# A change to a kernel

A Trainium2 kernel in raw Bass. Each change is traced through the code before it is run; then its result is given, and at the end why.

## The inputs

From the reference program:

~~~python
D_MODEL = 1024
BATCH = 1
SEQ = 2048
DEPTH = 2
CHUNK = 64
N_META = 16
Q_BLOCK = 128
N_MIXERS = 2
MLA_HEADS = 16
QK_NOPE = 64
QK_ROPE = 32
V_HEAD = 64
Q_LORA = 384
KV_LORA = 256
MLA_WIDTH = MLA_HEADS * V_HEAD
MLA_IN = Q_LORA + KV_LORA + QK_ROPE + MLA_WIDTH
ROPE_BASE = 10000.0
CONV_WIDTH = D_MODEL
CONV_K = 3
CONV_IN = 4 * CONV_WIDTH
DN_ALPHA = (2 * DEPTH) ** 0.25
DN_BETA = (8 * DEPTH) ** -0.25
N_MLA_LAYERS = (DEPTH + 1) // 2
N_CONV_LAYERS = DEPTH // 2
LN_EPS = 1e-5
RMS_EPS = 1e-6
NEG_INF = -1e30
kernel_name = 'chunked_mla_shortconv_deepnorm_trunk'
_drawn_inputs = setup_inputs
def setup_inputs(seed: int = 0) -> dict:
    key = jax.random.key(seed)
    ks = jax.random.split(key, 20)
    f32 = jnp.float32
    nrm = lambda k, shape, s: jax.random.normal(k, shape, f32) * s
    x = nrm(ks[0], (BATCH, SEQ, D_MODEL), 1.0)
    offset = jax.random.randint(ks[1], (BATCH, 1), 0, 8, dtype=jnp.int32) * CHUNK
    positions = (offset + jnp.arange(SEQ, dtype=jnp.int32)[None, :]).astype(jnp.int32)
    meta_tokens = nrm(ks[2], (N_META, D_MODEL), 1.0)
    ln_g = 1.0 + nrm(ks[3], (DEPTH, D_MODEL), 0.02)
    ln_b = nrm(ks[4], (DEPTH, D_MODEL), 0.02)
    mla_w_in = nrm(ks[5], (N_MLA_LAYERS, D_MODEL, MLA_IN), D_MODEL ** -0.5)
    mla_q_norm_g = 1.0 + nrm(ks[6], (N_MLA_LAYERS, Q_LORA), 0.02)
    mla_w_uq = nrm(ks[7], (N_MLA_LAYERS, Q_LORA, MLA_HEADS * (QK_NOPE + QK_ROPE)), Q_LORA ** -0.5)
    mla_kv_norm_g = 1.0 + nrm(ks[8], (N_MLA_LAYERS, KV_LORA), 0.02)
    mla_w_uk = nrm(ks[9], (N_MLA_LAYERS, KV_LORA, MLA_HEADS * QK_NOPE), KV_LORA ** -0.5)
    mla_w_uv = nrm(ks[10], (N_MLA_LAYERS, KV_LORA, MLA_HEADS * V_HEAD), KV_LORA ** -0.5 * DN_BETA)
    mla_w_o = nrm(ks[11], (N_MLA_LAYERS, MLA_WIDTH, D_MODEL), MLA_WIDTH ** -0.5 * DN_BETA)
    conv_w_in = nrm(ks[12], (N_CONV_LAYERS, D_MODEL, CONV_IN), D_MODEL ** -0.5)
    conv_w = nrm(ks[13], (N_CONV_LAYERS, CONV_K, CONV_WIDTH), CONV_K ** -0.5)
    conv_w_out = nrm(ks[14], (N_CONV_LAYERS, CONV_WIDTH, D_MODEL), CONV_WIDTH ** -0.5 * DN_BETA)
    return {'x': x, 'positions': positions, 'meta_tokens': meta_tokens,
            'ln_g': ln_g, 'ln_b': ln_b,
            'mla_w_in': mla_w_in, 'mla_q_norm_g': mla_q_norm_g, 'mla_w_uq': mla_w_uq,
            'mla_kv_norm_g': mla_kv_norm_g, 'mla_w_uk': mla_w_uk, 'mla_w_uv': mla_w_uv,
            'mla_w_o': mla_w_o,
            'conv_w_in': conv_w_in, 'conv_w': conv_w, 'conv_w_out': conv_w_out}
def setup_inputs(seed=0):
    import zlib
    import numpy as np
    out = dict(_drawn_inputs(seed))
    spreads = {}
    factors = {'meta_tokens': 8.0,
     'mla_w_in': 5.577,
     'mla_q_norm_g': 8.0,
     'mla_w_uq': 6.371,
     'mla_kv_norm_g': 8.0,
     'mla_w_uk': 6.791,
     'mla_w_uv': 5.574,
     'mla_w_o': 5.581}
    for name, (base, spread) in spreads.items():
        noise = np.random.default_rng([zlib.crc32(name.encode()), seed]).standard_normal(out[name].shape)
        drawn = base * np.exp(spread * noise) if base else spread * noise
        out[name] = __import__('jax').numpy.asarray(drawn.astype(out[name].dtype))
    for name, factor in factors.items():
        out[name] = (out[name] * factor).astype(out[name].dtype)
    return out
~~~

## The kernel

This version passes the check below. Parts that the changes do not touch are left out, as marked.

~~~python
import concourse.bass as bass
import numpy as np
from concourse import mybir
from collections import namedtuple
from contextlib import ExitStack
F32 = mybir.dt.float32
F32R = mybir.dt.float32r
I32 = mybir.dt.int32
ALU = mybir.AluOpType
ACT = mybir.ActivationFunctionType
AX = mybir.AxisListType.X
P = 128
D = 1024
KD = D // P
SEQ, META = 2048, 16
T = SEQ + META
PAD = P - META
TP = T + PAD
HEADS, NOPE, ROPE, VH = 16, 64, 32, 64
PAIRS = HEADS // 2
QL, KVL = 384, 256
KQ, KKV = QL // P, KVL // P
# ... lines 23 to 27 left out
HALF = 512
NT = SEQ // P
# ... lines 30 to 35 left out
def split_matmul(nc, out, w_hi, w_lo, x_hi, x_lo, start, stop):
    nc.tensor.matmul(out, w_hi, x_hi, start=start, stop=False)
    nc.tensor.matmul(out, w_hi, x_lo, start=False, stop=False)
    return nc.tensor.matmul(out, w_lo, x_hi, start=False, stop=stop)
# ... lines 40 to 43 left out
CA = 258
# ... lines 45 to 61 left out
OUTS = [(kind, g) + o for kind, g in STEPS_P if kind != "p" for o in outputs_of(kind, g)]
# ... lines 63 to 65 left out
STAGE = 8
def stage_slots():
    slot, stores, after, at = [], [0] * STAGE, [], 0
    last, queries_stored = [None] * STAGE, []
# ... lines 70 to 92 left out
    last, loads, free, value = [-1] * 4, [0] * 4, [], []
# ... lines 94 to 111 left out
def load_queries(sp, raw, h, queries, semaphore, parts=range(3)):
# ... lines 113 to 117 left out
def load_values(sp, raw_v, h, v_d, semaphore, parts=range(3)):
    cols = slice(h * VH, h * VH + VH)
# ... lines 120 to 126 left out
def stage_p(nc, own, dram):
    x_a, w_x, w_uk, w_uv, w_uq, pos, constants, ident_d, k_d, kr_d, v_d, queries, z_d, sines_d = dram
    wx_hi, wx_lo, region, rot, stage = own.big_hi, own.big_lo, own.region, own.rot, own.stage
    work, small, w_raw = own.work, own.small, own.w_raw
    stored = own.stored
    with ExitStack() as ctx:
        sb = lambda n, s, d=F32: ctx.enter_context(nc.sbuf_tensor(n, s, d))
        sem = lambda n: ctx.enter_context(nc.semaphore(n))
        x_raw = own.x_raw.rearrange("p (k t) -> p k t", t=CA)
        x_hi, x_lo = sb("p_x_hi", [P, 2, KD, CA], F32R), sb("p_x_lo", [P, 2, KD, CA], F32R)
        means, consts = own.means, own.consts
        g_sb, rc = consts[:, 0:KKV + KQ], consts[:, KKV + KQ:]
        banks = ctx.enter_context(nc.psum_tensor("p_banks", [P, 8, HALF], F32))
# ... lines 140 to 144 left out
        k_hi, k_lo, q_hi, q_lo = first_parts(own)
# ... lines 146 to 412 left out
        def _(pe):
# ... lines 414 to 444 left out
            def make(r):
# ... lines 446 to 466 left out
                else:
                    w = W_SLOT[6 + m]
                    for k in range(KD):
                        last = split_matmul(nc, bank, wx_hi[:, w, k * P:k * P + P], wx_lo[:, w, k * P:k * P + P],
# ... lines 471 to 494 left out
        def _(dve):
# ... lines 496 to 540 left out
            def normalise(g):
                n, first = tiles_of(g), 0 if g < NCA else KKV
                for j in range(n):
                    last = nc.vector.scalar_tensor_tensor(craw[:, j, :], craw[:, j, :], g_sb[:, first + j:first + j + 1], rt, ALU.mult, ALU.mult)
# ... lines 545 to 548 left out
            def take(r):
                dve.wait_ge(made, r + 1)
                stage_free(dve, r)
                if OUTS[r][2] == "r":
                    for table, to in ((0, stage_of(r)), (64, sines_of(r))):
                        for part in (0, 64):
                            last = nc.vector.tensor_tensor(to[part:part + 64], bank_of(r)[part:part + 64], rot[table:table + 64, chunk_cols(OUTS[r][1])], ALU.mult)
# ... lines 556 to 558 left out
            def split_half(g, n):
                dve.wait_ge(xh_done, 2 * g + n + 1)
                part = slice(4 * n, 4 * n + 4)
                ins = nc.vector.tensor_tensor(x_lo[:, g, part], x_raw[:, part, :], x_hi[:, g, part].bitcast(F32), ALU.subtract)
# ... lines 563 to 597 left out
            for kind, g in STEPS_P:
# ... lines 599 to 684 left out
                if chain:
                    latent(g + 1)
# ... lines 687 to 695 stand in the diff
    sizes = [T, 2 * KQ * CA, 6 * CA, 4 * HALF, KD * CA, STAGE * CA]
    arena = ground[:, 0:sum(sizes)]
    rot, work, small, w_raw, x_raw, stage = (arena[:, sum(sizes[:n]):sum(sizes[:n + 1])] for n in range(6))
    raw_v = work[:, 0:(NT + 1) * VH]
    o_b, o_t = (arena[:, at:at + 2 * P + META] for at in (T + (NT + 1) * VH, T + (NT + 1) * VH + 2 * P + META))
    p = arena[:, sum(sizes) - PSLOTS * HALF:].rearrange("p (a b) -> p a b", b=HALF)
# ... lines 702 to 709 stand in the diff
UNITS = len(UNIT_CHUNKS)
RING, MAXCH = 5, 5
# ... lines 712 to 742 left out
SCORES = [(h, u, j, x) for h in range(HEADS) for u in range(UNITS) for j in unit_tiles(u) for x in range(chunk_count(u, j))]
SCORE_AT = {s: n for n, s in enumerate(SCORES)}
PRODUCTS = [(h, u, x) for h in range(HEADS) for u in range(UNITS) for x in range(len(UNIT_CHUNKS[u]))]
TURNED = [(SCORE_AT[h, u, j, x], g) for g, (h, u, x) in enumerate(PRODUCTS) for j in unit_tiles(u) if x < chunk_count(u, j)]
# ... lines 747 to 750 left out
PER_HEAD = len(SCORES) // HEADS
# ... lines 752 to 754 left out
def steps(order):
# ... lines 756 to 758 left out
    last = [letter for letter, late in zip(order, lagging) if late]
    out = []
    for letter in first + list(order) * (HEADS - 1) + last:
# ... lines 762 to 766 left out
WO_PIECES = KD
SUMS_BEFORE = 5
LAST_SUMS_AT = len(TURNED) - 2
GATE = T // 4
FIRST_STAGED = (PSLOTS * HALF - STAGE * CA) // HALF
def stage_b(nc, own, dram):
    k_d, v_d, queries, z_d, w_o, o_d, r_d, g_d = dram
    ident, wo_hi, wo_lo, raw, raw_v, p, o_b, o_t = own.ident, own.big_hi, own.big_lo, own.rot, own.raw_v, own.p, own.o_b, own.o_t
    stored = own.stored
    k_hi, k_lo, q_hi, q_lo = first_parts(own)
    raw_w = own.work[:, 0:D]
    with ExitStack() as ctx:
        sb = lambda n, s, d=F32: ctx.enter_context(nc.sbuf_tensor(n, s, d))
        sem = lambda n: ctx.enter_context(nc.semaphore(n))
        v = sb("b_v", [P, 2, NT + 1, 2 * VH], F32R)
        pt_hi, pt_lo = sb("b_pt_hi", [P, 2, 8 * P], F32R), sb("b_pt_lo", [P, 2, 8 * P], F32R)
        sizes = [2 * MAXCH, 8, 2 * (NT + 1) * MAXCH, 2 * (NT + 1), 1]
        cmax, nmax, csum, r_sb, zero = (own.small_b[:, sum(sizes[:i]):sum(sizes[:i + 1])] for i in range(5))
        cmax, r_sb = (a.rearrange("p (a b) -> p a b", a=2) for a in (cmax, r_sb))
        csum = csum.rearrange("p (a b c) -> p a b c", a=2, c=MAXCH)
        banks = ctx.enter_context(nc.psum_tensor("b_ring", [P, RING, HALF], F32))
        tb = ctx.enter_context(nc.psum_tensor("b_transposed", [P, 2, 4, P], F32))
        ob = ctx.enter_context(nc.psum_tensor("b_o_ps", [P, HALF], F32))
        raw_in, raw_v_in = sem("b_raw_in"), sem("b_raw_v_in")
        zero_set, tb_set = sem("b_zero_set"), sem("b_tb_set")
        first_hi, first_split, hi_done = sem("b_first_hi"), sem("b_first_split"), sem("b_hi_done")
        keys_loaded = lambda h: 64 * (h - 1) + 16
        queries_loaded = lambda h: 64 * h
        k_split, q_split, v_split, wo_split = sem("b_k_split"), sem("b_q_split"), sem("b_v_split"), sem("b_wo_split")
        scores, m_done, exps = sem("b_scores"), sem("b_m_done"), sem("b_exps")
        t_done, pt_hi_done, pt_split, pv_done = sem("b_t_done"), sem("b_pt_hi_done"), sem("b_pt_split"), sem("b_pv_done")
# ... lines 798 to 808 stand in the diff
            w = unit_width(u)
            return pt[:, g % 2, 0:blocks * w].rearrange("p (c q) -> p c q", q=w)
        raw_gate = raw[:, :].rearrange("p (a t) -> p a t", t=GATE)
        gate_cols = lambda m: slice(m % 4 * GATE, m % 4 * GATE + GATE)
        @block.sync
        def _(sp):
            def next_keys(h):
                if h:
                    sp.wait_ge(q_split, h)
                if h >= 3:
                    sp.wait_ge(gate_out, 16 * (2 * h - 4))
                sp.dma_start(raw[0:64, :], k_d[(h + 1) // 2, 64 * ((h + 1) % 2):64 * ((h + 1) % 2) + 64, :]).then_inc(raw_in, 16)
            def next_queries(h, parts):
                sp.wait_ge(k_split, h + 1)
                load_queries(sp, raw, h + 1, queries, raw_in, parts)
            def next_values(h, parts):
# ... lines 825 to 831 left out
            def next_weights(h):
                sp.wait_ge(v_split, h + 1)
                sp.dma_start(raw_w, w_o[h]).then_inc(raw_v_in, 16)
            def output(n):
                h, u = n // UNITS, n % UNITS
                sp.wait_ge(o_done, n + 1)
                rows = o_d[h // 2, 64 * (h % 2):64 * (h % 2) + 64, :]
                t0 = META + 2 * P * u
                sp.dma_start(rows[:, t0:t0 + 2 * P], o_t[half(n), 0:2 * P]).then_inc(o_out[n % 2], 16)
                if u == 0:
                    sp.dma_start(rows[:, 0:META], o_t[half(n), 2 * P:]).then_inc(o_out[n % 2], 16)
            def sums(h):
                sp.wait_ge(r_done, h + 1)
                sp.dma_start(r_d[h:h + 1, META:T].rearrange("a (j p) -> p (a j)", p=P), r_sb[:, h % 2, 0:NT], allow_slow_non_contiguous=True).then_inc(r_out, 16)
                sp.dma_start(r_d[h:h + 1, 0:META].rearrange("a p -> p a"), r_sb[0:META, h % 2, NT:], allow_slow_non_contiguous=True).then_inc(r_out, 16)
            def last_sums():
                sp.wait_ge(r_copied, 1)
                sp.dma_start(r_d[HEADS - 1:HEADS, META:T].rearrange("a (j p) -> (a j) p", p=P), r_t[0:NT, :]).then_inc(r_out, 16)
# ... lines 850 to 856 stand in the diff
                sp.dma_start(own.meta[:, META_LAST], o_d[KD - 1, :, 0:META]).then_inc(own.meta_in, 16)
            def meta_sums():
                sp.wait_ge(r_out, 32 * HEADS)
                for e in range(2):
                    sp.dma_start(own.meta[64 * e:64 * e + 64, META_SUMS], r_d[HEADS - 2 + e:HEADS - 1 + e, 0:META].to_broadcast([64, META])).then_inc(own.meta_in, 16)
            def ungated(m):
                pair = m // 4
                if m == 0:
                    for s in range(STAGE):
                        sp.wait_ge(stored[s], STORED[s])
                if m % 4 == 0:
                    sp.wait_ge(r_out, 32 * (2 * pair + 2))
                    sp.wait_ge(o_out[0], 16 * same_parity((2 * pair + 2) * UNITS - 2))
                    sp.wait_ge(o_out[1], 16 * same_parity((2 * pair + 2) * UNITS - 1))
                if m:
                    sp.wait_ge(gate_out, 16 * m)
# ... lines 873 to 967 left out
        def _(act):
            act.wait_ge(sums_set, 4)
            for letter, n in SCALAR_STEPS:
                if letter == "E":
                    if n == RING:
                        nc.scalar.activation(v[:, 0, 1:, 0:VH], raw_v_blocks[:, 1:], ACT.Copy).then_inc(first_hi, 1)
                        nc.scalar.activation(v[0:META, 0, 0, 0:VH], raw_v_blocks[0:META, 0], ACT.Copy).then_inc(first_hi, 1)
                    h, u, j, x = SCORES[n]
# ... lines 976 to 979 left out
                    if n == FIRST_STAGED:
                        for s in range(STAGE):
                            act.wait_ge(stored[s], STORED[s])
                    if n >= PSLOTS:
                        act.wait_ge(t_done, TURNED_AT[n - PSLOTS] + 1)
                    nc.scalar.activation(p[0:rows, n % PSLOTS, 0:w], banks[0:rows, n % RING, 0:w], ACT.Exp,
                                         bias=nmax[0:rows, tile % 8:tile % 8 + 1],
                                         accum_out=csum[0:rows, h % 2, j, x:x + 1]).then_inc(exps, 1)
                elif letter == "H":
# ... lines 989 to 994 stand in the diff
                    act.wait_ge(t_done, n + 1)
                    if g >= 2:
                        act.wait_ge(pv_done, g - 1)
                    nc.scalar.activation(turned(pt_hi, g, u, nb)[:, :, tile_columns(u, j)], tb[:, n % 2, 0:nb, 0:rows], ACT.Copy).then_inc(pt_hi_done, 1)
                else:
                    w = unit_width(n)
                    act.wait_ge(pv_done, UNIT_ENDS[n] + 1)
# ... lines 1002 to 1007 stand in the diff
                    if n and n % PER_HEAD == 0:
                        pe.wait_ge(q_split, h)
                    if n >= RING:
                        pe.wait_ge(exps, n - RING + 1)
# ... lines 1012 to 1014 left out
                    split_matmul(nc, banks[0:rows, n % RING, 0:w], q_hi[:, h % 2, t0:t0 + rows], q_lo[:, h % 2, t0:t0 + rows],
                                 k_hi[:, h % 2, k0:k0 + w], k_lo[:, h % 2, k0:k0 + w], True, True).then_inc(scores, 1)
                elif letter == "T":
                    if n == LAST_SUMS_AT:
                        pe.wait_ge(r_done, HEADS)
                        nc.tensor.transpose(banks[0:NT + 1, 0, 0:P], r_sb[:, (HEADS - 1) % 2, :], ident[:, :]).then_inc(r_turned, 1)
                    if n == 0:
                        pe.wait_ge(tb_set, 1)
                    s, _ = TURNED[n]
                    _, u, j, x = SCORES[s]
                    rows = tile_tokens(j)[1]
                    pe.wait_ge(exps, s + 1)
# ... lines 1027 to 1029 left out
                    for c, (_, keys, _) in enumerate(tile_blocks(u, j, x)):
                        last = nc.tensor.transpose(tb[0:keys, n % 2, c, 0:rows], p[0:rows, s % PSLOTS, col:col + keys], ident[0:rows, 0:rows])
# ... lines 1032 to 1037 stand in the diff
                            pe.wait_ge(first_split, 2)
                        else:
# ... lines 1040 to 1043 left out
                    part_of = lambda c: slice(P if n in UNIT_ENDS and c == len(blocks) - 1 else 0,
                                              2 * P + META if blocks[c][1] == META and u == 0 else 2 * P)
                    pe.wait_ge(pt_hi_done, LAST_TURNED[n] + 1)
                    for c, (k0, keys, vb) in enumerate(blocks):
                        nc.tensor.matmul(ob[:, part_of(c)], v[:, h % 2, vb, :], turned(pt_hi, n, u, len(blocks))[:, c, part_of(c)],
                                         start=(x == 0 and c == 0), stop=False)
                    pe.wait_ge(pt_split, LAST_TURNED[n] + 1)
                    for c, (k0, keys, vb) in enumerate(blocks):
# ... lines 1052 to 1057 stand in the diff
            def then(ins):
# ... lines 1059 to 1064 stand in the diff
                    dve.wait_ge(r_out, 32 * (h - 1))
                nc.vector.reduce_sum(r_sb[:, h % 2, 0:NT], csum[:, h % 2, 0:NT, :], axis=AX)
                then(nc.vector.reduce_sum(r_sb[:, h % 2, NT:], csum[:, h % 2, NT:, 0:1], axis=AX))
                nc.vector.reciprocal(r_sb[:, h % 2, :], r_sb[:, h % 2, :]).then_inc(r_done, 1)
            for letter, n in VECTOR_STEPS:
                if letter == "M":
                    if n == RING:
                        nc.vector.memset(tb[:, :, :, :], 0.0).then_inc(tb_set, 1)
                    if n == RING + 3:
                        dve.wait_ge(first_hi, 2)
                        nc.vector.tensor_tensor(v[:, 0, 1:, VH:], raw_v_blocks[:, 1:], v[:, 0, 1:, 0:VH].bitcast(F32), ALU.subtract).then_inc(first_split, 1)
                        nc.vector.tensor_tensor(v[0:META, 0, 0, VH:], raw_v_blocks[0:META, 0], v[0:META, 0, 0, 0:VH].bitcast(F32), ALU.subtract).then_inc(first_split, 1)
                    h, u, j, x = SCORES[n]
                    if n % PER_HEAD == RING + 3 and h:
                        inverse_sums(h - 1)
                    rows, w, chunks = tile_tokens(j)[1], sum(b[1] for b in tile_blocks(u, j, x)), chunk_count(u, j)
                    tile, bank = TILE_NUMBER[h, u, j], banks[:, n % RING]
                    dve.wait_ge(scores, n + 1)
# ... lines 1083 to 1085 left out
                    ins = nc.vector.tensor_reduce(top, bank[0:rows, 0:w], AX, ALU.max, negate=(chunks == 1))
                    if chunks == 1:
                        ins.then_inc(m_done, 1)
                    elif x == chunks - 1:
                        then(ins)
# ... lines 1091 to 1096 stand in the diff
                    _, u, j, x = SCORES[s]
                    nb, rows = len(tile_blocks(u, j, x)), tile_tokens(j)[1]
                    hi, lo = (turned(pt, g, u, nb)[:, :, tile_columns(u, j)] for pt in (pt_hi, pt_lo))
                    dve.wait_ge(pt_hi_done, n + 1)
                    nc.vector.tensor_tensor(lo, tb[:, n % 2, 0:nb, 0:rows], hi.bitcast(F32), ALU.subtract).then_inc(pt_split, 1)
                else:
                    w = unit_width(n)
                    dve.wait_ge(o_copied, n + 1)
                    if n >= 2:
                        dve.wait_ge(o_out[n % 2], 16 * same_parity(n - 2))
                    nc.vector.tensor_tensor(o_t[half(n), 0:w], ob[0:64, 0:w], o_b[half(n), 0:w], ALU.add).then_inc(o_done, 1)
NTC = TP // P
def half_stats(nc, y, stats, half):
    nc.vector.bn_stats(stats[:, 6 * half:6 * half + 6], y[:, half * HALF:half * HALF + HALF])
# ... lines 1111 to 1124 left out
LAG_C = 1
LAST_C = NTC - 1
WD = 344
# ... lines 1128 to 1133 left out
KH = KD // 2
# ... lines 1135 to 1166 left out
SPLIT_BEHIND = {5: range(0, 3), 6: range(3, 4), 2: range(4, 7), 7: range(7, 10), 4: range(10, 12), 3: range(12, 16)}
def add_matmul(nc, out, w_hi, w_lo, x_hi, x_lo, start, stop):
# ... lines 1169 to 1175 stand in the diff
        sb = lambda n, s, d=F32: ctx.enter_context(nc.sbuf_tensor(n, s, d))
        sem = lambda n: ctx.enter_context(nc.semaphore(n))
# ... lines 1178 to 1180 left out
        small, tiles = sb("c_small", [P, 9 * P]), sb("c_tiles", [P, 6 * D])
        ht_all, gb_all, stats = sb("c_ht", [P, 2 * KD * P]), sb("c_ln", [P, 2 * D]), sb("c_stats", [P, 2, 24])
        cu, taps = sb("d_cu", [P, 2 * WD]), sb("d_taps", [P, 3 * KD])
        gt_hi, gt_lo = (part(gt, n * 2 * KD * P, 2 * KD * P).rearrange("p (a k t) -> p a k t", a=2, t=P) for n in range(2))
        g_in = g_tiles[:, :].bitcast(F32).rearrange("p (a k t) -> p a k t", a=3, t=P)
        last_in, z_in, r_in = (part(small, n * 3 * P, 3 * P).rearrange("p (a t) -> p a t", t=P) for n in range(3))
        rows, y = ([part(tiles, (2 * i + n) * D, D) for i in range(3)] for n in range(2))
        ht, gb_ln = ht_all[:, :].rearrange("p (a k t) -> p a k t", a=2, t=P), gb_all[:, :].rearrange("p (a c) -> p a c", c=D)
        h_raw = part(ground, 0, KD * 2 * WD).rearrange("p (k t) -> p k t", t=2 * WD)
        h_sum = part(ground, KD * 2 * WD, 3 * KH * WD).rearrange("p (s k t) -> p s k t", s=3, t=WD)
        as_pair = lambda a: a.rearrange("p (g k c) -> p g k c", g=2, k=2)
        w_raw = [as_pair(part(ground, KD * 2 * WD + 3 * KH * WD, 4 * KH * P)), as_pair(part(tiles, 0, 2 * D))]
        w_sum = [a.rearrange("p (s c) -> p s c", s=4) for a in (part(tiles, 4 * D, 2 * D), gb_all[:, :])]
        u = part(small, 0, 3 * WD).rearrange("p (a t) -> p a t", t=WD)
        gate_b, s = part(tiles, 2 * D, 2 * WD), part(tiles, 2 * D + 2 * WD, 2 * WD)
        y_d = part(ht_all, 0, 2 * DSTEP).rearrange("p (a t) -> p a t", t=DSTEP)
        w_places = {m: (big, 2 * n * KH * P) for n, m in enumerate(FIRST_USE[:6])}
        w_places[FIRST_USE[6]] = (gt, 2 * KH * WD)
        w_hi, w_lo = ({m: part(a, at + n * KH * P, KH * P) for m, (a, at) in w_places.items()} for n in range(2))
        places = {1: (rows_first, 0), 5: (rows_first, 2 * KH * WD), 4: (gt, 0), 6: (g_tiles, 0)}
        places.update({m: (big, at) for m, (at, done) in BIG_ROWS.items()})
        h_hi, h_lo = ({m: part(a, at + n * KH * WD, KH * WD).rearrange("p (k t) -> p k t", t=WD) for m, (a, at) in places.items()} for n in range(2))
        banks = ctx.enter_context(nc.psum_tensor("cd_banks", [P, 8, HALF], F32))
        later_w, later_gt = part(ground, 0, KD * D).rearrange("p (k c) -> p k c", c=D), [part(ground, KD * D, D), part(ground, KD * D + 2 * D, D)]
        e_hi, e_lo = ([part(big, at, HALF) for at in LATER_PLACES[n::2]] for n in range(2))
        e_gt_hi, e_gt_lo = (part(rows_first, n * 2 * D, 2 * D).rearrange("p (a t) -> p a t", t=D) for n in range(2))
        e_y, e_rows, e_gb = (a.rearrange("p (a c) -> p a c", c=D) for a in (part(tiles, 0, 2 * D), part(tiles, 4 * D, 2 * D), gb_all[:, :]))
        e_stats = stats[:, 0]
        e_ps = lambda par, half: banks[:, (6, 2)[par] + half]
        y_ps = lambda i, half: banks[:, 2 * (i % 2) + half]
        h_ps = lambda i, half: banks[:, 4 + 2 * (i % 2 if i < LAST_C else 1) + half]
        BANK = {m: n for m, n in zip((1, 6, 7, 4, 2, 5, 3), ((2, 5), (2, 5), (2, 5), (2, 5), (4, 1), (3, 0), (3, 0)))}
        bank = lambda n, m: banks[:, BANK[m][n % 2], 0:WD]
# ... lines 1214 to 1216 left out
        weighted, gated, gt_hi_done, gt_split = sem("c_weighted"), sem("c_gated"), sem("c_gt_hi_done"), sem("c_gt_split")
        wo_done, last_done, y_done, th_done, ht_done = sem("c_wo_done"), sem("c_last_done"), sem("c_y_done"), sem("c_th_done"), sem("c_ht_done")
# ... lines 1219 to 1233 left out
        gated_raw = lambda i: g_in[:, i % 3, 0:KD - 1] if i else meta[:, 0:KD - 1]
        last_raw = lambda i: last_in[:, i % 3] if i else meta[:, META_LAST]
# ... lines 1236 to 1260 left out
        def _(sp):
# ... lines 1262 to 1396 left out
            for half in range(2):
                cols = slice(half * HALF, half * HALF + HALF)
                sp.wait_ge(e_last_affined, half + 1)
                sp.dma_start(out[SEQ - P:SEQ, cols], e_y[:, 1, cols]).then_inc(e_rows_out[1], 16)
# ... lines 1401 to 1403 left out
        def _(act):
            def gate_hi(i):
                n = tokens(i)[1]
# ... lines 1407 to 1415 stand in the diff
                nc.scalar.activation(stats[0:n, i % 2, 16:17], stats[0:n, i % 2, 14:15], ACT.Abs_reciprocal_sqrt).then_inc(rooted, 1)
            def turn(i):
                n = tokens(i)[1]
                if i >= 2:
                    act.wait_ge(ht_out[i % 2], 16 * (i // 2))
                for half in range(2):
                    act.wait_ge(th_done, 2 * i + half + 1)
                    nc.scalar.activation(ht[:, i % 2, 4 * half:4 * half + 4, 0:n],
                                         h_ps(i, half).rearrange("p (k t) -> p k t", t=P)[:, :, 0:n], ACT.Copy).then_inc(ht_done, 1)
                act.wait_ge(ht_done, 2 * i + 2)
                act.dma_start(h_t_d[:, :, at_row(i):at_row(i) + n].rearrange("k p t -> p k t"), ht[:, i % 2, :, 0:n]).then_inc(ht_out[i % 2], 16)
# ... lines 1427 to 1539 left out
                    later_hi(i, par)
            later_root(NTE // 2 - 1, 0)
# ... lines 1542 to 1547 stand in the diff
                for half in range(2):
                    if i >= 2:
                        pe.wait_ge(y_done, 2 * (i - 2) + half + 1)
                    cols = slice(half * HALF, half * HALF + HALF)
                    for k in range(KD):
                        last = split_matmul(nc, y_ps(i, half)[0:n], gt_hi[:, i % 2, k, 0:n], gt_lo[:, i % 2, k, 0:n],
                                            wo_hi[:, k, cols], wo_lo[:, k, cols], k == 0, k == KD - 1)
                    last.then_inc(wo_done, 1)
            def project_last(i):
                pe.wait_ge(gt_split, 2 * i + 2)
                pe.wait_ge(y_done, 2 * (i - 2) + 2)
                for k in range(KD):
                    for half in range(2):
                        cols = slice(half * HALF, half * HALF + HALF)
                        last = split_matmul(nc, y_ps(i, half), gt_hi[:, i % 2, k], gt_lo[:, i % 2, k],
                                            wo_hi[:, k, cols], wo_lo[:, k, cols], k == 0, k == KD - 1)
                    last.then_inc(last_done, 1)
                    if k == KD - 2:
                        turn(i - LAG_C)
            def turn(i):
                n = tokens(i)[1]
                pe.wait_ge(affined, i + 1)
                before = i - 2 if i < LAST_C else i - 1
                for half in range(2):
                    if i >= 2:
                        pe.wait_ge(ht_done, 2 * before + half + 1)
                    for b in range(4):
                        k = half * 4 + b
                        last = nc.tensor.transpose(h_ps(i, half)[:, b * P:b * P + n], y[i % 3][0:n, k * P:k * P + P], ident[0:n, 0:n])
# ... lines 1577 to 1586 stand in the diff
                pe.wait_ge(w_split, W_AT[n, m])
                if n % PER_PASS == 0:
                    pe.wait_ge(h_split, 7 * p + FIRST_USE.index(m) + 1)
                if n < 2 and m in (1, 2, 5):
                    at = BANK[m][n]
                    if at < 4:
                        pe.wait_ge(y_done, 2 * (LAST_C if at < 2 else LAST_C - 1) + 2)
                    else:
                        pe.wait_ge(ht_done, 2 * (LAST_C - 2) + 2)
# ... lines 1596 to 1605 left out
                for k in range(KH):
                    cols = slice(k * P, k * P + P)
                    last = add_matmul(nc, bank(n, m), w_hi[m][:, cols], w_lo[m][:, cols], h_hi[m][:, k], h_lo[m][:, k],
# ... lines 1609 to 1615 left out
            with pe.Fori(0, NTE // 2) as i:
                for par in range(2):
                    t = i * 2 + par
                    pe.wait_ge(e_gt_split, t + 3)
                    for half in range(2):
                        pe.wait_ge(e_y_done, t * 2 + (half + 1))
                        for k in range(KD):
                            piece = half * KD + k
                            pe.wait_ge(e_w_split, piece + 1)
                            last = split_matmul(nc, e_ps(par, half), e_gt_hi[:, par, k * P:k * P + P], e_gt_lo[:, par, k * P:k * P + P],
                                                e_hi[piece], e_lo[piece], k == 0, k == KD - 1)
                        last.then_inc(e_wo_done, 1)
        @block.vector
        def _(dve):
            steps = [0]
            def then(ins):
                steps[0] += 1
                ins.then_inc(dve_step, 1)
                dve.wait_ge(dve_step, steps[0])
            def gate(i):
                n = tokens(i)[1]
                dve.wait_ge(*raw_loaded(i))
                nc.vector.tensor_tensor(z_raw(i)[:, 0:n], z_raw(i)[:, 0:n], r_raw(i)[:, 0:n], ALU.mult).then_inc(weighted, 1)
                dve.wait_ge(weighted, i + 1)
# ... lines 1640 to 1649 stand in the diff
                if i >= 3:
                    dve.wait_ge(rows_out[i % 3], 16 * (i // 3))
                    dve.wait_ge(th_done, 2 * (i - 3) + 2)
                for half in range(2):
                    cols = slice(half * HALF, half * HALF + HALF)
                    if i < LAST_C:
                        dve.wait_ge(wo_done, 2 * i + half + 1)
                    else:
                        dve.wait_ge(last_done, KD)
                    nc.vector.scalar_tensor_tensor(y[i % 3][0:n, cols], rows[i % 3][0:n, cols], ALPHA, y_ps(i, half)[0:n], ALU.mult, ALU.add).then_inc(y_done, 1)
# ... lines 1660 to 1746 left out
            def later_norm(i, par, last=False):
# ... lines 1748 to 1755 left out
                for half in range(2):
                    cols = slice(half * HALF, half * HALF + HALF)
# ... lines 1758 to 1763 left out
                if last:
                    for half in range(2):
                        cols = slice(half * HALF, half * HALF + HALF)
# ... lines 1767 to 1847 left out
def lay_out(x, positions, meta_tokens, ln_g, ln_b, mla_w_in, mla_q_norm_g, mla_w_uq, mla_kv_norm_g,
            mla_w_uk, mla_w_uv, mla_w_o, conv_w_in, conv_w, conv_w_out):
    f32 = np.float32
    own = np.ascontiguousarray
# ... lines 1852 to 1857 left out
    half = np.power(f32(10000.0), -np.arange(0, ROPE, 2, dtype=f32) / f32(ROPE))
# ... lines 1859 to 1868 left out
    return {
# ... lines 1870 to 1877 left out
        "w_o": own(mla_w_o[0].reshape(KD, P, D)),
# ... lines 1879 to 1883 left out
def program(nc, ins, out):
    scratch = lambda n, s: nc.dram_tensor(n, s, F32, kind="Internal").ap()
    k_d, kr_d, v_d, z_d = scratch("keys", [PAIRS, P, T]), scratch("rope_keys", [ROPE, T]), scratch("values", [T, D]), scratch("gates", [KD, P, T])
    queries = scratch("queries", [PAIRS, P, T]), scratch("cos_queries", [HEADS // 4, P, T]), scratch("sin_queries", [HEADS // 4, P, T])
    o_d, r_d, og_d = scratch("o_t", [KD, P, T]), scratch("inverse_sums", [HEADS, T]), scratch("o_gated", [KD, P, T])
    s_d = scratch("weight_sums", [PER_PASS, P, 4 * KH * P])
    sines_d = scratch("sines", [2, P, QUARTER])
# ... lines 1891 to 1905 stand in the diff
    from concourse.bass_utils import run_bass_kernel_spmd
    nc = bacc.Bacc("TRN2", target_bir_lowering=False, num_devices=1)
    arrays = lay_out(**{n: np.asarray(a) for n, a in inputs.items()})
    ins = {n: nc.dram_tensor(n, a.shape, mybir.dt.from_np(a.dtype), kind="ExternalInput").ap() for n, a in arrays.items()}
    out = nc.dram_tensor("out", (SEQ, D), F32, kind="ExternalOutput").ap()
    program(nc, ins, out)
    result = run_bass_kernel_spmd(nc, [arrays], core_ids=[0])
    return result.results[0]["out"].reshape(1, SEQ, D)
~~~

## The check

Each version is built for the chip and then run in the instruction-level simulator with its race detector on. The run must end, and the outputs must be finite and agree with the reference within bounds. A version can fail by a data race, a semaphore race, a deadlock, NaN or inf, wrong values, a read of memory that it has not written, or a refusal by the build. The simulator fills memory that was never written with NaN and refuses most reads of bytes that still belong to an earlier tile.

## Change 1, to the kernel above

~~~diff
--- before.py
+++ after.py
@@ -687,9 +687,9 @@
                 for r in mine[first + 4:]:
                     take(r)
 PSLOTS = 14
-Own = namedtuple("Own", "region big_hi big_lo rot work small w_raw x_raw stage means consts small_b raw_v o_b o_t p ident stored o_out r_out gate_out meta meta_in")
+Own = namedtuple("Own", "region big_hi big_lo rot work small w_raw x_raw stage means consts small_b raw_v o_b o_t p ident stored o_out r_out gate_out meta meta_in meta_first")
 GROUND_P = 2 * P + KKV + KQ + 3
-def own_memory(nc, ctx, outer, ident, ground, big_hi, big_lo):
+def own_memory(nc, ctx, outer, ident, meta_first, ground, big_hi, big_lo):
     sb = lambda n, s, d=F32: ctx.enter_context(nc.sbuf_tensor(n, s, d))
     sem = lambda n: outer.enter_context(nc.semaphore(n))
     region = sb("region", [P, 8 * T], F32R)
@@ -702,8 +702,10 @@
     means, consts = (ground[:, sum(sizes) + at:sum(sizes) + to] for at, to in ((0, 2 * P), (2 * P, GROUND_P)))
     return Own(region, big_hi, big_lo, rot, work, small, w_raw, x_raw, stage, means.rearrange("p (a c) -> p a c", c=P), consts, ground[:, sum(sizes):], raw_v, o_b, o_t, p, ident,
                [sem(f"stored{i}") for i in range(STAGE)],
-               [sem(f"o_out{i}") for i in range(2)], sem("r_out"), sem("gate_out"), work[:, 2 * P:2 * P + (KD + 3) * META].rearrange("p (a t) -> p a t", t=META), sem("meta_in"))
-META_LAST, META_GATE, META_SUMS, META_IN = KD - 1, KD, KD + 1, 80
+               [sem(f"o_out{i}") for i in range(2)], sem("r_out"), sem("gate_out"), work[:, 2 * P:2 * P + (KD + 3) * META].rearrange("p (a t) -> p a t", t=META), sem("meta_in"), meta_first)
+META_LAST, META_GATE, META_SUMS, META_IN = KD - 1, KD, KD + 1, 64
+META_READY, META_PARTS = 6, KD - 1
+META_EARLY = 4
 def first_parts(own):
     return [own.region[:, 2 * n * T:2 * n * T + 2 * T].rearrange("p (a t) -> p a t", t=T) for n in range(4)]
 UNIT_CHUNKS = [(2,), (2, 2), (3, 3), (2, 3, 3), (3, 3, 4), (3, 3, 3, 3), (3, 3, 4, 4), (3, 3, 3, 3, 4)]
@@ -798,11 +800,14 @@
         o_copied, o_done, o_out = sem("b_o_copied"), sem("b_o_done"), own.o_out
         r_done, r_out, dve_step = sem("b_r_done"), own.r_out, sem("b_dve_step")
         r_turned, r_copied = sem("b_r_turned"), sem("b_r_copied")
+        meta_gated_in, meta_hi_done, meta_split = sem("b_meta_gated_in"), sem("b_meta_hi_done"), sem("b_meta_split")
         r_t = own.work[0:NT + 1, 0:P]
         gate_in, weighted, gated, sums_set = (sem("b_" + n) for n in ("gate_in", "weighted", "gated", "sums_set"))
         gate_out = own.gate_out
         block = ctx.enter_context(nc.Block())
         raw_v_blocks = raw_v.rearrange("p (b d) -> p b d", d=VH)
+        meta_parts = [a[:, 0, 0:(META_PARTS - 1) * META].rearrange("p (k t) -> p k t", t=META) for a in (k_hi, k_lo)]
+        meta_first = [own.meta_first[:, n * META:n * META + META] for n in range(2)]
         half = lambda n: slice(64 * (n % 2), 64 * (n % 2) + 64)
         unit_width = lambda n: 2 * P + META if n % UNITS == 0 else 2 * P
         def turned(pt, g, u, blocks):
@@ -850,7 +855,7 @@
                 sp.dma_start(r_d[HEADS - 1:HEADS, 0:META], r_t[NT:NT + 1, 0:META]).then_inc(r_out, 16)
             def meta_tile():
                 sp.wait_ge(gate_out, 16 * (2 * HEADS - 4))
-                sp.dma_start(own.meta[:, 0:KD - 1], g_d[0:KD - 1, :, 0:META].rearrange("k p t -> p k t")).then_inc(own.meta_in, 16)
+                sp.dma_start(own.meta[:, 0:KD - 1], g_d[0:KD - 1, :, 0:META].rearrange("k p t -> p k t")).then_inc(meta_gated_in, 16)
                 sp.dma_start(own.meta[:, META_GATE], z_d[KD - 1, :, 0:META]).then_inc(own.meta_in, 16)
                 for n in range(2):
                     sp.wait_ge(o_out[0], 16 * same_parity((HEADS - 1 - n) * UNITS))
@@ -989,6 +994,11 @@
                     if n == LAST_SUMS_AT:
                         act.wait_ge(r_turned, 1)
                         nc.scalar.activation(r_t, banks[0:NT + 1, 0, 0:P], ACT.Copy).then_inc(r_copied, 1)
+                    if n == len(TURNED) - META_READY:
+                        act.wait_ge(meta_gated_in, 16)
+                        act.wait_ge(scores, PER_HEAD * (HEADS - 1))
+                        nc.scalar.activation(meta_parts[0], own.meta[:, 1:META_PARTS], ACT.Copy).then_inc(meta_hi_done, 1)
+                        nc.scalar.activation(meta_first[0], own.meta[:, 0], ACT.Copy).then_inc(meta_hi_done, 1)
                     s, g = TURNED[n]
                     _, u, j, x = SCORES[s]
                     nb, rows = len(tile_blocks(u, j, x)), tile_tokens(j)[1]
@@ -1002,6 +1012,11 @@
                     nc.scalar.activation(o_b[half(n), 0:w], ob[64:P, 0:w], ACT.Copy).then_inc(o_copied, 1)
         @block.tensor
         def _(pe):
+            def meta_products(half, parts):
+                cols = slice(half * HALF, half * HALF + HALF)
+                for k in parts:
+                    hi, lo = (meta_first if k == 0 else [a[:, k - 1] for a in meta_parts])
+                    split_matmul(nc, banks[0:META, half], hi, lo, wo_hi[:, k, cols], wo_lo[:, k, cols], k == half, False)
             for letter, n in TENSOR_STEPS:
                 if letter == "S":
                     h, u, j, x = SCORES[n]
@@ -1032,6 +1047,13 @@
                         col += keys
                     last.then_inc(t_done, 1)
                 else:
+                    if n == len(PRODUCTS) - 1:
+                        pe.wait_ge(meta_split, 2)
+                        pe.wait_ge(wo_split, WO_PIECES)
+                        pe.wait_ge(exps, len(SCORES))
+                        pe.wait_ge(r_copied, 1)
+                        meta_products(0, range(META_PARTS))
+                        meta_products(1, range(1, META_EARLY))
                     h, u, x = PRODUCTS[n]
                     if n % PRODUCTS_PER_HEAD == 0:
                         if h == 0:
@@ -1052,6 +1074,7 @@
                         last = nc.tensor.matmul(ob[:, part_of(c)], v[:, h % 2, vb, :], turned(pt_lo, n, u, len(blocks))[:, c, part_of(c)],
                                                 start=False, stop=(n in UNIT_ENDS and c == len(blocks) - 1))
                     last.then_inc(pv_done, 1)
+            meta_products(1, range(META_EARLY, META_PARTS))
         @block.vector
         def _(dve):
             steps = [0]
@@ -1059,6 +1082,10 @@
                 steps[0] += 1
                 ins.then_inc(dve_step, 1)
                 dve.wait_ge(dve_step, steps[0])
+            def split_meta():
+                dve.wait_ge(meta_hi_done, 2)
+                nc.vector.tensor_tensor(meta_parts[1], own.meta[:, 1:META_PARTS], meta_parts[0].bitcast(F32), ALU.subtract).then_inc(meta_split, 1)
+                nc.vector.tensor_tensor(meta_first[1], own.meta[:, 0], meta_first[0].bitcast(F32), ALU.subtract).then_inc(meta_split, 1)
             def inverse_sums(h):
                 dve.wait_ge(exps, PER_HEAD * (h + 1))
                 if h >= 2:
@@ -1091,6 +1118,8 @@
                         nc.vector.tensor_reduce(nmax[0:rows, tile % 8:tile % 8 + 1], cmax[0:rows, tile % 2, 0:chunks], AX, ALU.max,
                                                 negate=True).then_inc(m_done, 1)
                 elif letter == "L":
+                    if n == len(TURNED) - META_READY + 2:
+                        split_meta()
                     if n == len(TURNED) - SUMS_BEFORE:
                         inverse_sums(HEADS - 1)
                     s, g = TURNED[n]
@@ -1169,7 +1198,7 @@
     nc.tensor.matmul(out, w_hi, x_hi, start=start, stop=False, skip_group_check=True)
     nc.tensor.matmul(out, w_hi, x_lo, start=False, stop=False, skip_group_check=True)
     return nc.tensor.matmul(out, w_lo, x_hi, start=False, stop=stop, skip_group_check=True)
-def stage_cde(nc, ident, ground, big, o_out, r_out, gate_out, meta, meta_in, dram):
+def stage_cde(nc, ident, ground, big, o_out, r_out, gate_out, meta, meta_in, meta_first, dram):
     x_rows, og_d, o_d, z_d, r_d, ln, h_d, h_t_d, w_conv, taps_d, s_d, g_d, w_out, ln_e, out = dram
     wo_hi, wo_lo = (big[:, n * KD * D:(n + 1) * KD * D].rearrange("p (k c) -> p k c", c=D) for n in range(2))
     with ExitStack() as ctx:
@@ -1407,9 +1436,10 @@
                 act.wait_ge(*raw_loaded(i))
                 if i >= 2:
                     act.wait_ge(wo_done, 2 * (i - 2) + 2)
-                nc.scalar.activation(gt_hi[:, i % 2, 0:KD - 1, 0:n], gated_raw(i)[:, :, 0:n], ACT.Copy).then_inc(gt_hi_done, 1)
+                if i:
+                    nc.scalar.activation(gt_hi[:, i % 2, 0:KD - 1, 0:n], gated_raw(i)[:, :, 0:n], ACT.Copy).then_inc(gt_hi_done, 1)
                 act.wait_ge(gated, i + 1)
-                nc.scalar.activation(gt_hi[:, i % 2, KD - 1, 0:n], last_raw(i)[:, 0:n], ACT.Copy).then_inc(gt_hi_done, 1)
+                nc.scalar.activation(gt_hi[:, i % 2, KD - 1, 0:n], last_raw(i)[:, 0:n], ACT.Copy).then_inc(gt_hi_done, 1 if i else 2)
             def root(i):
                 n = tokens(i)[1]
                 act.wait_ge(var_done, i + 1)
@@ -1542,6 +1572,17 @@
             later_root(NTE // 2 - 1, 1)
         @block.tensor
         def _(pe):
+            def finish_meta():
+                for half in range(2):
+                    cols = slice(half * HALF, half * HALF + HALF)
+                    if half:
+                        split_matmul(nc, y_ps(0, half)[0:META], meta_first[:, 0:META], meta_first[:, META:], wo_hi[:, 0, cols], wo_lo[:, 0, cols], False, False)
+                for half in range(2):
+                    cols = slice(half * HALF, half * HALF + HALF)
+                    pe.wait_ge(gt_split, 2)
+                    last = split_matmul(nc, y_ps(0, half)[0:META], gt_hi[:, 0, KD - 1, 0:META], gt_lo[:, 0, KD - 1, 0:META],
+                                        wo_hi[:, KD - 1, cols], wo_lo[:, KD - 1, cols], False, True)
+                    last.then_inc(wo_done, 1)
             def project(i):
                 n = tokens(i)[1]
                 pe.wait_ge(gt_split, 2 * i + 2)
@@ -1577,10 +1618,10 @@
                     last.then_inc(th_done, 1)
             for free, n in ((e_gt_split, 2), (e_wo_done, 4), (e_y_done, 4)):
                 pe.sem_inc(free, n)
-            for i in range(LAST_C):
+            finish_meta()
+            for i in range(1, LAST_C):
                 project(i)
-                if i >= LAG_C:
-                    turn(i - LAG_C)
+                turn(i - LAG_C)
             project_last(LAST_C)
             for n, m in DORDER:
                 p = n // PER_PASS
@@ -1640,10 +1681,11 @@
                 nc.vector.tensor_tensor(last_raw(i)[:, 0:n], last_raw(i)[:, 0:n], z_raw(i)[:, 0:n], ALU.mult).then_inc(gated, 1)
             def gate_lo(i):
                 n = tokens(i)[1]
-                dve.wait_ge(gt_hi_done, 2 * i + 1)
-                nc.vector.tensor_tensor(gt_lo[:, i % 2, 0:KD - 1, 0:n], gated_raw(i)[:, :, 0:n], gt_hi[:, i % 2, 0:KD - 1, 0:n].bitcast(F32), ALU.subtract).then_inc(gt_split, 1)
+                if i:
+                    dve.wait_ge(gt_hi_done, 2 * i + 1)
+                    nc.vector.tensor_tensor(gt_lo[:, i % 2, 0:KD - 1, 0:n], gated_raw(i)[:, :, 0:n], gt_hi[:, i % 2, 0:KD - 1, 0:n].bitcast(F32), ALU.subtract).then_inc(gt_split, 1)
                 dve.wait_ge(gt_hi_done, 2 * i + 2)
-                nc.vector.tensor_tensor(gt_lo[:, i % 2, KD - 1, 0:n], last_raw(i)[:, 0:n], gt_hi[:, i % 2, KD - 1, 0:n].bitcast(F32), ALU.subtract).then_inc(gt_split, 1)
+                nc.vector.tensor_tensor(gt_lo[:, i % 2, KD - 1, 0:n], last_raw(i)[:, 0:n], gt_hi[:, i % 2, KD - 1, 0:n].bitcast(F32), ALU.subtract).then_inc(gt_split, 1 if i else 2)
             def residual(i):
                 n, st = tokens(i)[1], stats[:, i % 2]
                 dve.wait_ge(rows_in[i % 3], 16 * (i // 3 + 1))
@@ -1891,15 +1933,16 @@
     h_d, h_t_d, g_d = scratch("h_rows", [TP, D]), scratch("h_t", [KD, P, TP]), scratch("g_t", [KD, P, SEQ])
     with ExitStack() as ctx:
         ident = ctx.enter_context(nc.sbuf_tensor("identity", [P, P], F32))
+        meta_first = ctx.enter_context(nc.sbuf_tensor("meta_first", [P, 2 * META], F32R))
         ground = ctx.enter_context(nc.sbuf_tensor("ground", [P, GROUND], F32))
         with ExitStack() as early:
             big = early.enter_context(nc.sbuf_tensor("big", [P, 2 * KD * D], F32R))
             big_hi, big_lo = (big[:, n * KD * D:(n + 1) * KD * D].rearrange("p (k c) -> p k c", c=D) for n in range(2))
             with ExitStack() as inner:
-                own = own_memory(nc, inner, ctx, ident, ground, big_hi, big_lo)
+                own = own_memory(nc, inner, ctx, ident, meta_first, ground, big_hi, big_lo)
                 stage_p(nc, own, [ins[n] for n in ("x_a", "w_x", "w_uk", "w_uv", "w_uq", "pos", "constants", "ident")] + [k_d, kr_d, v_d, queries, z_d, sines_d])
                 stage_b(nc, own, [k_d, v_d, queries, z_d, ins["w_o"], o_d, r_d, og_d])
-            stage_cde(nc, ident, ground, big, own.o_out, own.r_out, own.gate_out, own.meta, own.meta_in,
+            stage_cde(nc, ident, ground, big, own.o_out, own.r_out, own.gate_out, own.meta, own.meta_in, own.meta_first,
                      [ins["x_rows"], og_d, o_d, z_d, r_d, ins["ln"][0], h_d, h_t_d, ins["w_conv"], ins["taps"], s_d, g_d, ins["w_out"], ins["ln"][1], out])
 def kernel(**inputs):
     import concourse.bacc as bacc
~~~

### Trace

1. The hunks, in order.
   - `Own` and `own_memory` gain `meta_first`. `META_IN` goes from 80 to 64. `META_READY=6`, `META_PARTS=7` and `META_EARLY=4` are new.
   - Stage B gets semaphores `meta_gated_in`, `meta_hi_done` and `meta_split`, views `meta_parts` in slot 0 of `k_hi`/`k_lo`, and two `meta_first` slices.
   - The first meta DMA now signals `meta_gated_in`.
   - ACT rounds the meta tile at turned step len-6. DVE makes the low parts at len-4.
   - PE multiplies into ring banks 0 and 1 around the last product.
   - Stage CDE takes `meta_first`. `gate_hi`/`gate_lo` skip pieces 0..6 for i=0 and increment by 2. `finish_meta` replaces `project(0)`.
   - `program` allocates `meta_first` [P,32] F32R.

2. Shapes. `meta_parts` is `a[:, 0, 0:(META_PARTS - 1) * META]`, columns 0..95 viewed as [P,6,16]. The source `own.meta[:, 1:META_PARTS]` is [P,6,16] too. `meta_first` slices are [P,16], as is `own.meta[:, 0]`. In `meta_products`, k=0 takes `meta_first`; k=1 takes index 0 and k=6 takes index 5. The stationary operand is [P,16], the moving one [P,512], and the output [16,512] fills one bank. All matmul operands are F32R views, and the low parts use `.bitcast(F32)` only to read.

3. Is every product formed once? Half 0: `range(7)` with start at k=0. Half 1: k=1..3 with start at k=1, since the flag is `k == half`; then k=4..6 after the loop; then k=0 in `finish_meta`. Both halves finish with k=7. That is eight pieces each, with one start each.

4. Do the partial sums survive to the next stage? Stage B allocates five ring banks, one bank of `tb` (2*4*128*4 = 4096 bytes, so two banks) and `ob`. Correcting the count: 5+2+1 = 8 banks, exactly full. With `b_ring` allocated first and `cd_banks` covering all eight, `y_ps(0, half)` = `banks[:, half]` is physical banks 0 and 1. Between the halves of the work PE writes `ob` only. The Trainium skill's PSUM page says only TensorE changes the written-bits and that a start clears one bank over the written quadrants, so `ob` starts leave banks 0 and 1 alone. `finish_meta` is the first tensor code issued in its stage's loop, and accumulates with start False. Its last group writes all 512 columns on partitions 0..15 under the new name before `residual(0)` reads.

5. Who still uses banks 0 and 1 at the last product? Scores: PE waits `exps >= len(SCORES)`, and the DVE maxima precede the exponentials. The sums transpose uses `banks[0:NT + 1, 0, 0:P]`, read by ACT; `pe.wait_ge(r_copied, 1)` covers it. `inverse_sums` reads SBUF.

6. Does that wait form a cycle? The last product needs the last turned step, so T(len-2), which issues `r_turned`, is earlier in PE order. H(len-2) on ACT then gives `r_copied`. H steps need `pv_done >= g-1`, hence for the last g only product g-2, which stands earlier than the new PE block. `meta_split` reaches 2 from L(len-4), after H(len-6). No dependency goes back to the last product.

7. Slot 0 of the keys. `h % 2` puts head 14 in slot 0 and head 15 in slot 1. ACT waits `scores >= PER_HEAD * 15`, so all head-14 reads are complete. No head 16 is loaded. DVE writes the low slot after `meta_hi_done >= 2`, ordered behind the same wait. PE waits `meta_split >= 2`, which covers the ACT writes transitively.

8. Can the meta read precede its data, or meet another owner? `own.meta` is `work` columns 256..431, inside `raw_w` and `raw_v`, outside `r_t` (0..127) and `o_b` (from 1088). ACT waits `meta_gated_in >= 16`, used by that one DMA, so no other increment meets it. The DMA itself waits `gate_out >= 448`, which is 28 pieces = seven pairs. The other four meta DMAs give 64, matching `META_IN`, and touch other columns.

9. Can the ACT wait at H(len-6) deadlock on the SP queue? The call place of `meta_tile` is left out. It waits for outputs 120 and 112, which do not need the last steps. If it stood behind `last_sums` or `output(127)`, ACT would wait for ever. Its separation from `meta_sums`, the function that does need the final sums, permits an early call, and nothing printed puts it late. This stays the main uncertainty.

10. `wo_split >= WO_PIECES`, i.e. 8: the increment lines are left out; `next_weights` loads one `w_o[h]` per piece, and `WO_PIECES = KD` fits one increment per piece.

11. Stage CDE counts. Tile 0: `gt_hi_done` jumps to 2, `gate_lo(0)` waits 2, `gt_split` goes to 2, and PE waits 2. For i=1 the waits are 3 and 4, as before. `finish_meta` gives `wo_done` 1 and 2, which `residual(0)` waits for. `gate_hi(2)` waits `wo_done >= 2`. For the last ordinary tile `project(i)` then `turn(i-1)` keeps its order; the dropped condition was false only for i=0. The early k=0 product reads `meta_first`, kept in the outer context and written a block earlier.

12. Space, stage B, in bytes per partition: region 66048, big 65536, identity 512, `v` 17408, `pt` 16384, new 128. `ground` must cover 11336+264 = 11600 columns and also `h_raw`, `h_sum`, `w_raw` of stage CDE: 5504+4128+2048 = 11680 columns, 46720 bytes. The sum is 212736 against about 208 KiB. That leaves less than 100, if `GROUND` is no larger than its visible uses. Stage CDE from visible uses comes to roughly 212200 with the new tensor. Both fit, tightly.

13. Weighing. The data, bank and count checks close. The riskiest new access is accumulation into bank 0 after the sums transpose, closed by `pe.wait_ge(r_copied, 1)`, with the carry over to `cd_banks` resting on equal banks. What remains possible is a hang from an unseen late `meta_tile` call, a build refusal from space, or an open accumulation group. The forecast is a pass.

Verdict before the run: it passes the check (chance of passing: 73 in 100).

### Result

The version read memory that it had not written, or went out of bounds.

~~~text
RuntimeError: Attempt to read data for psum tensor cd_banks (id: 5) accessed memory that's potentially conflicting with
  - b_ring (line 789, 
~~~

## Trying a fix

The message, cut after line 789, refuses a read through `cd_banks`: its bytes still belong to `b_ring`. Line 789 is where stage B allocates that tensor. `meta_products` leaves the sums of pieces 0 to 6 (half 0) and 1 to 6 (half 1) in its banks 0 and 1. The change's `finish_meta` then adds through `y_ps(0, half)`, banks 0 and 1 of the new `cd_banks`, with start False; such a matmul reads the old sum. Step 4 checked equal banks and written-bits, but equal addresses do not make one tensor. The repair has to keep one owner alive over both stages. All 8 banks are taken in every stage, so two extra banks cannot be had; one outer tensor of 8 banks, handed to all three stages, keeps every bank where it was. `meta_first`, `ground` and `big` already live across the stages, so no other printed carry-over has this slip.

~~~diff
--- before.py
+++ after.py
@@ -125,5 +125,5 @@
             b = (n - 1) * (NT // 2)
             sp.dma_start(blocks[:, 1 + b:1 + b + NT // 2, :], v_d[META + P * b:META + P * b + T // 2 // P * P, cols].rearrange("(b p) c -> p b c", p=P)).then_inc(semaphore, 16)
-def stage_p(nc, own, dram):
+def stage_p(nc, own, banks, dram):
     x_a, w_x, w_uk, w_uv, w_uq, pos, constants, ident_d, k_d, kr_d, v_d, queries, z_d, sines_d = dram
     wx_hi, wx_lo, region, rot, stage = own.big_hi, own.big_lo, own.region, own.rot, own.stage
@@ -137,5 +137,4 @@
         means, consts = own.means, own.consts
         g_sb, rc = consts[:, 0:KKV + KQ], consts[:, KKV + KQ:]
-        banks = ctx.enter_context(nc.psum_tensor("p_banks", [P, 8, HALF], F32))
         craw, sq = (work[:, n * KQ * CA:(n + 1) * KQ * CA].rearrange("p (k t) -> p k t", t=CA) for n in range(2))
         ms, rt, tmp, kt, ksh, krs = (small[:, n * CA:n * CA + CA] for n in range(6))
@@ -772,5 +771,5 @@
 GATE = T // 4
 FIRST_STAGED = (PSLOTS * HALF - STAGE * CA) // HALF
-def stage_b(nc, own, dram):
+def stage_b(nc, own, banks, dram):
     k_d, v_d, queries, z_d, w_o, o_d, r_d, g_d = dram
     ident, wo_hi, wo_lo, raw, raw_v, p, o_b, o_t = own.ident, own.big_hi, own.big_lo, own.rot, own.raw_v, own.p, own.o_b, own.o_t
@@ -787,7 +786,6 @@
         cmax, r_sb = (a.rearrange("p (a b) -> p a b", a=2) for a in (cmax, r_sb))
         csum = csum.rearrange("p (a b c) -> p a b c", a=2, c=MAXCH)
-        banks = ctx.enter_context(nc.psum_tensor("b_ring", [P, RING, HALF], F32))
-        tb = ctx.enter_context(nc.psum_tensor("b_transposed", [P, 2, 4, P], F32))
-        ob = ctx.enter_context(nc.psum_tensor("b_o_ps", [P, HALF], F32))
+        tb = banks[:, RING:RING + 2].rearrange("p a (b c) -> p a b c", c=P)
+        ob = banks[:, RING + 2]
         raw_in, raw_v_in = sem("b_raw_in"), sem("b_raw_v_in")
         zero_set, tb_set = sem("b_zero_set"), sem("b_tb_set")
@@ -1199,5 +1197,5 @@
     nc.tensor.matmul(out, w_hi, x_lo, start=False, stop=False, skip_group_check=True)
     return nc.tensor.matmul(out, w_lo, x_hi, start=False, stop=stop, skip_group_check=True)
-def stage_cde(nc, ident, ground, big, o_out, r_out, gate_out, meta, meta_in, meta_first, dram):
+def stage_cde(nc, ident, ground, big, o_out, r_out, gate_out, meta, meta_in, meta_first, banks, dram):
     x_rows, og_d, o_d, z_d, r_d, ln, h_d, h_t_d, w_conv, taps_d, s_d, g_d, w_out, ln_e, out = dram
     wo_hi, wo_lo = (big[:, n * KD * D:(n + 1) * KD * D].rearrange("p (k c) -> p k c", c=D) for n in range(2))
@@ -1230,5 +1228,4 @@
         places.update({m: (big, at) for m, (at, done) in BIG_ROWS.items()})
         h_hi, h_lo = ({m: part(a, at + n * KH * WD, KH * WD).rearrange("p (k t) -> p k t", t=WD) for m, (a, at) in places.items()} for n in range(2))
-        banks = ctx.enter_context(nc.psum_tensor("cd_banks", [P, 8, HALF], F32))
         later_w, later_gt = part(ground, 0, KD * D).rearrange("p (k c) -> p k c", c=D), [part(ground, KD * D, D), part(ground, KD * D + 2 * D, D)]
         e_hi, e_lo = ([part(big, at, HALF) for at in LATER_PLACES[n::2]] for n in range(2))
@@ -1935,4 +1932,5 @@
         ident = ctx.enter_context(nc.sbuf_tensor("identity", [P, P], F32))
         meta_first = ctx.enter_context(nc.sbuf_tensor("meta_first", [P, 2 * META], F32R))
+        banks = ctx.enter_context(nc.psum_tensor("banks", [P, 8, HALF], F32))
         ground = ctx.enter_context(nc.sbuf_tensor("ground", [P, GROUND], F32))
         with ExitStack() as early:
@@ -1941,7 +1939,7 @@
             with ExitStack() as inner:
                 own = own_memory(nc, inner, ctx, ident, meta_first, ground, big_hi, big_lo)
-                stage_p(nc, own, [ins[n] for n in ("x_a", "w_x", "w_uk", "w_uv", "w_uq", "pos", "constants", "ident")] + [k_d, kr_d, v_d, queries, z_d, sines_d])
-                stage_b(nc, own, [k_d, v_d, queries, z_d, ins["w_o"], o_d, r_d, og_d])
-            stage_cde(nc, ident, ground, big, own.o_out, own.r_out, own.gate_out, own.meta, own.meta_in, own.meta_first,
+                stage_p(nc, own, banks, [ins[n] for n in ("x_a", "w_x", "w_uk", "w_uv", "w_uq", "pos", "constants", "ident")] + [k_d, kr_d, v_d, queries, z_d, sines_d])
+                stage_b(nc, own, banks, [k_d, v_d, queries, z_d, ins["w_o"], o_d, r_d, og_d])
+            stage_cde(nc, ident, ground, big, own.o_out, own.r_out, own.gate_out, own.meta, own.meta_in, own.meta_first, banks,
                      [ins["x_rows"], og_d, o_d, z_d, r_d, ins["ln"][0], h_d, h_t_d, ins["w_conv"], ins["taps"], s_d, g_d, ins["w_out"], ins["ln"][1], out])
 def kernel(**inputs):
~~~

`meta_products` and `finish_meta` now name one live tensor, so no read meets an earlier owner. The split 5 + 2 + 1 = 8 keeps the ring, `tb` and `ob` on separate banks, PSUM stays exactly full, and SBUF and semaphore counts do not move. The risks are a left-out line that depends on a removed handle, and a wrong value or race in stage CDE that the stop hid. The run had already ended stage B's meta work, which favours a pass. Chance of passing: 84 in 100.

The patched version passed the check.

The pass bears out that the change of owner was the fault and that no second one hid behind it. The patch gives the carried sums one owner and gives up no part of the change; it was not run on a chip. If both old allocations begin at the same bank, the chip's work is the same before and after, and the patch then only quiets the check. The carried sums do not pass through stage P; it had to join because the shared tensor is allocated before it and takes all eight banks. With one owner, a read of bank bytes left by an earlier stage is no longer refused.

## Why change 1 failed

The deciding rule is the checker's: it refuses most reads of an earlier tensor's bytes through a new one before they are written through it, here the read of an adding matmul. It comes from the stated check and the message. Before the change `project(0)` opened each group with `k == 0`, so nothing written under the old name was read.

By the Trainium skill's PSUM page, written-bits belong to physical PSUM and aliasing tensors share them. A chip would therefore add correctly if both allocations begin at the same bank, which is likely but not printed (not run). Only the checker objects to the name.

The trace in hindsight. Step 4 tested the chip's written-bits and thought of the new name only for the last group's writes before `residual(0)` reads. It did not ask the same of the adding matmuls, which come before those writes are complete. Step 13 repeated this with "resting on equal banks". The step could have been decided from the printed lines: `nc.psum_tensor("b_ring", ...)` and `nc.psum_tensor("cd_banks", ...)` are each entered in their own stage's context.

Step 11 checked the owning context only for `meta_first`, which does stand in the outer context, and not for the banks.

The late `meta_tile` call that step 9 feared is not a fault that the patched version has: the patch leaves that call alone, and the run ended.

To carry over. When a change leaves data in on-chip memory in one stage and reads it in another, check that both stages use the same live tensor. A PSUM accumulation that one stage starts and another finishes with start False is such a case. An adding matmul reads the old bytes, and equal bank numbers under two names do not satisfy this checker.
